# A change to a kernel

A Trainium2 kernel in raw Bass. Each change is traced through the code before it is run; then its result is given, and at the end why.

## The inputs

From the reference program:

~~~python
D_MODEL = 1024
BATCH = 1
SEQ = 1024
DEPTH = 2
DEC_BATCH = 1
DEC_SEQ = 64
PAST_LEN = 1024
CHUNK = 64
D_MIX = D_MODEL
A_WIDTH = D_MIX // 2
A_BLOCKS = 8
A_BLOCK_W = A_WIDTH // A_BLOCKS
CONV_W = 4
LRU_C = 8.0
B_HEAD_DIM = 64
B_WIDTH = D_MIX // 4
B_HEADS = B_WIDTH // B_HEAD_DIM
IDX_HEADS = 8
IDX_DIM = 32
TOPK_MAX = 256
C_HALF = 32
C_HEAD_DIM = 2 * C_HALF
C_WIDTH = D_MIX // 4
C_HEADS = C_WIDTH // C_HEAD_DIM
Q_BLOCK = 128
EPS = 1e-6
IN_SIZES = (A_WIDTH, A_WIDTH, B_WIDTH, B_WIDTH, B_WIDTH, B_WIDTH, IDX_HEADS * IDX_DIM, IDX_DIM, IDX_HEADS,
            C_WIDTH, C_WIDTH, C_WIDTH, C_WIDTH)
D_IN = sum(IN_SIZES)
kernel_name = 'hybrid_rglru_dsa_diffattn_stream_step'
~~~

The reference program's inputs, by name, type and shape:

~~~text
x_prompt: float32 [1, 1024, 1024]
x_sample: float32 [1, 64, 1024]
cache_a_conv: float32 [2, 1, 3, 512]
state_a_h: float32 [2, 1, 512]
cache_b_k: float32 [2, 1, 1024, 4, 64]
cache_b_v: float32 [2, 1, 1024, 4, 64]
cache_b_kidx: float32 [2, 1, 1024, 32]
cache_c_k: float32 [2, 1, 1024, 4, 64]
cache_c_v: float32 [2, 1, 1024, 4, 64]
norm_pre: float32 [2, 1024]
norm_post: float32 [2, 1024]
w_in: float32 [2, 1024, 3368]
w_out: float32 [2, 1024, 1024]
a_conv_w: float32 [2, 4, 512]
a_conv_b: float32 [2, 512]
a_rg_w: float32 [2, 8, 64, 64]
a_rg_b: float32 [2, 512]
a_in_w: float32 [2, 8, 64, 64]
a_in_b: float32 [2, 512]
a_lambda: float32 [2, 512]
c_lam_q1: float32 [2, 32]
c_lam_k1: float32 [2, 32]
c_lam_q2: float32 [2, 32]
c_lam_k2: float32 [2, 32]
c_subln: float32 [2, 64]
~~~

## The kernel

This version passes the check below. Parts that the changes do not touch are left out, as marked.

~~~python
import concourse.bass as bass
from concourse import mybir
from contextlib import ExitStack
DEPTH = 2
P = 128
DM = 1024
KT = DM // P
NPR, NSA = 1024, 64
N = NPR + NSA
NT = 9
SAMPLE = NT - 1
PAST = 1024
AW = 512
AJ = AW // P
TAPS = 4
AXW = (TAPS - 1) + NPR + (TAPS - 1) + NSA
ACW = AXW - (TAPS - 1)
AS0 = NPR + TAPS - 1
HB, DB = 4, 64
HC, DC = 4, 64
CHALF = 32
HI, DI = 8, 32
TOPK = 256
EPS = 1e-6
LRU_C = 8.0
BW = 256
UW = 256
BANK = 512
LOWEST = -3.4028234663852886e38
MASKED = -1e30
UNITS = ["iq", "ik", "ax0", "ax1", "ag0", "ag1", "ck", "cq", "bk", "bq", "bv", "bg", "cv", "cg"]
RING = 2
SIDE = [("iq", 0, 0), ("iq", 1, 0)] + [("ax0", s, p) for p in range(3) for s in range(2)]
SIDE += [("ax1", s, p) for p in range(2) for s in range(2)]
SIDE_STEPS = [(m, k, k + 1) for m, j in enumerate(SIDE) if j[2] < 2 for k in range(8)]
SIDE_STEPS += [(m, 0, 8) for m, j in enumerate(SIDE) if j[2] == 2]
SIDE_STEPS.sort()
SIDE_LAST = [max(n for n, z in enumerate(SIDE_STEPS) if z[0] == m) for m in range(len(SIDE))]
XB = 4
C_CONVW, C_CONVB, C_RB, C_IB, C_LAM, C_BUF, C_H0 = 0, 16, 20, 24, 28, 32, 44
C_GPRE, C_INIT, C_LAMV, C_SUB = 48, 56, 58, 58 + 4 * CHALF
C_N = C_SUB + DC
def rows(t):
    return P if t < SAMPLE else NSA
def width(t):
    return P * (t + 1) if t < SAMPLE else PAST + NSA
def pieces(w):
    return [(c, min(BANK, w - c)) for c in range(0, w, BANK)]
def even_pieces(w):
    n = -(-w // BANK)
    assert w % (2 * n) == 0 or w == PAST + NSA
    return [(c, BANK * i, min(-(-w // n) + -(-w // n) % 2, w - c)) for i, c in
            enumerate(range(0, w, -(-w // n) + -(-w // n) % 2))]
SCORED = [t for t in range(NT) if width(t) > TOPK]
SC0, _at = {}, 0
for _t in SCORED:
    SC0[_t] = _at
    _at += width(_t)
SCW = _at
IXW = SCW // 2 + N
ORDER = [2, SAMPLE, 3, 0, 1, 4, 5, 6, 7]
BITS = 31
SPLITS = [8, 8, BITS - 16]
FIRST_PROJ = 3
BACKLOG = 4
YTR = 2
def schedule():
    units = [(t, kind, h) for t in ORDER for kind in "CB" for h in range(4)]
    steps = []
    per = 8
    waiting = []
    finish = []
    def qk(i):
        return [("qk", i, m) for m in range(2 if units[i][1] == "C" else 1)]
    def some_proj():
        if not waiting:
            return []
        n, q = waiting.pop(0)
        return [("proj", n, q)] + ([("square", n)] if q == 3 else [])
    steps += qk(0)
    for i, (t, kind, h) in enumerate(units):
        nk = -(-width(t) // P)
        groups = [("tr", i, g) for g in range(-(-nk // 4))]
        nxt = qk(i + 1) if i + 1 < len(units) else []
        fill = []
        if i >= per * (ORDER.index(SAMPLE) + 1) + FIRST_PROJ and (kind == "C" or len(waiting) > BACKLOG):
            fill = some_proj()
        steps += nxt[:1]
        pv = [("pv", i - 1)] if i else []
        if len(groups) == 1:
            steps += pv
        if finish:
            steps.append(("rows", finish.pop(0)))
        steps += nxt[1:] + fill + groups[:1]
        if fill and fill[-1][0] == "square":
            finish.append(fill[-1][1])
        if len(groups) > 1:
# ... lines 98 to 113 left out
ATT, STEPS = schedule()
SLOTJOBS = [("xt", t) for t in range(NT)] + [("fm", "iq", 0), ("fm", "iq", 1), ("fm", "ik", 0), ("iw",)]
# ... lines 116 to 121 left out
MIDDLE = [("fm", u, s) for u in UNITS[3:6] for s in range(2)]
# ... lines 123 to 126 left out
TMG = [(0, 4), (4, 8), (8, 9)]
SLOTJOBS += [("tm", u, g) for u in UNITS[10:] for g in range(len(TMG))]
SLOTJOBS += [s for s in STEPS if s[0] == "qk"]
SLOT = {k: n for n, k in enumerate(SLOTJOBS)}
UNIT_END = {u: ("fm", u, 1) for u in UNITS[:10]} | {u: ("tm", u, 2) for u in UNITS[10:]} | {"ik": ("iw",)}
MAPS = [s for s in STEPS if s[0] == "qk"]
TJOB = {k: n for n, k in enumerate([s for s in STEPS if s[0] in ("tr", "ytr")])}
def groups_of(i):
    return -(-(-(-width(ATT[i][0]) // P)) // 4)
def build(nc, x0, w_in, acst, gate_w, npost, w_out, ckT, kidxT, vcache,
          y, o_k, o_ik, o_v, o_conv, o_h):
    f32, bf16, i32, u16 = mybir.dt.float32, mybir.dt.bfloat16, mybir.dt.int32, mybir.dt.uint16
    ALU = mybir.AluOpType
    ACT = mybir.ActivationFunctionType
    X = mybir.AxisListType.X
    ctx = ExitStack()
    with ctx:
        f32r = mybir.dt.float32r
        room = [nc.sbuf_base]
        def region(name, cols):
            at = (room[0] + 31) // 32 * 32
            room[0] = at + 4 * cols
            return nc.alloc_sbuf_tensor_at(name, [P, cols], f32, offset=at), at
        def rounded(name, cols, at):
            return nc.alloc_sbuf_tensor_at(name, [P, cols], f32r, offset=at)
        def sb(name, cols, dt=f32):
            at = (room[0] + 31) // 32 * 32
            room[0] = at + cols * (2 if dt == bf16 else 4)
            return nc.alloc_sbuf_tensor_at(name, [P, cols], dt, offset=at)
# ... lines 156 to 161 left out
        r_sc, at_sc = region("r_sc", SCW)
# ... lines 163 to 166 left out
        cst = sb("cst", C_N)
        ident = sb("ident", P)
        diagm = sb("diagm", P, bf16)
        chunk = sb("chunk", P, bf16)
# ... lines 171 to 175 left out
        smi = sb("smi", 32, i32)
        xnT = r_xn[:, :].rearrange("p (k n) -> p k n", k=KT)
        kTc = r_xn[:, 0:4 * PAST].rearrange("p (c n) -> p c n", c=4)
        vc = r_xn[:, 4 * PAST:8 * PAST].rearrange("p (k n) -> p k n", k=8)
        wo = r_xn[:, 0:KT * DM].rearrange("p (k n) -> p k n", k=KT)
        qk = r_qk[:, :].rearrange("p (c n) -> p c n", c=8)
        QK0 = {"ck": 0, "cq": 2, "bk": 4, "bq": 6}
# ... lines 183 to 186 left out
        xsq = r_vg[:, 2 * XB * DM:(2 * XB + 1) * DM]
        rl = [r_vg[:, b * N:(b + 1) * N] for b in range(2)]
        ac = [r_vg[:, j * ACW:(j + 1) * ACW] for j in range(AJ)]
        tw = [r_vg[:, (AJ + j) * ACW:(AJ + j + 1) * ACW] for j in range(AJ)]
        tall = r_vg[:, AJ * ACW:2 * AJ * ACW]
        ax = [r_ax[:, j * AXW:(j + 1) * AXW] for j in range(AJ)]
        yTb = r_ax[:, 0:4 * N].rearrange("p (c n) -> p c n", c=4)
        ag = r_ag[:, :].rearrange("p (j n) -> p j n", j=AJ)
        iks = rounded("iks", N, at_ix)
        ikcs = rounded("ikcs", PAST, at_ix + 4 * N)
        ikf = r_ix[:, N + PAST:2 * N + PAST]
        ikc = r_sc[:, SCW - PAST:SCW]
        iqs = [rounded("iqs%d" % b, HI * P, at_vg + 4 * (2 * N + b * HI * P)) for b in range(2)]
        iqp = [rounded("iq_" + b, 2 * N, at_vg + 4 * (2 * N + 2 * HI * P + n * 2 * N)) for n, b in enumerate(("hi", "lo"))]
        iq3 = [a[:, :].rearrange("p (c n) -> p c n", c=2) for a in iqp]
        iqs4 = [a[:, :].rearrange("p (g c n) -> p g c n", g=4, c=2) for a in iqs]
        qpc = r_ix[:, SCW // 2:SCW // 2 + 8 * P].rearrange("p (h m c n) -> p h m c n", h=2, m=2, c=2)
        qpb = r_sc[:, 4 * N:4 * N + 4 * P].rearrange("p (h c n) -> p h c n", h=2, c=2)
        ixh = r_ix[:, :].bitcast(bf16)
        unsel = {t: ixh[:, SC0[t]:SC0[t] + width(t)] for t in SCORED}
        eqs = ixh[:, SCW:SCW + N]
        eqn = r_ix[:, :].bitcast(u16)[:, SCW + N:SCW + 2 * N]
        sc = {t: r_sc[:, SC0[t]:SC0[t] + width(t)] for t in SCORED}
        ex = [r_sc[:, b * N:(b + 1) * N] for b in range(4)]
        ring = [r_w[:, b * KT * UW:(b + 1) * KT * UW].rearrange("p (k n) -> p k n", k=KT) for b in range(RING)]
        pT = [r_w[:, b * NT * P:(b + 1) * NT * P].rearrange("p (k n) -> p k n", k=NT) for b in range(2)]
        yt = [r_w[:, 2 * NT * P + b * 512:2 * NT * P + (b + 1) * 512] for b in range(2)]
# ... lines 214 to 219 left out
        ssx, rsx = sm[:, 0:NT], sm[:, 16:16 + NT]
        iw = sm[:, 32:32 + NT * HI].rearrange("p (t h) -> p t h", t=NT)
        cnt, need = sm[:, 104:111], sm[:, 112:119]
        bitf = sm[:, 120:121]
# ... lines 224 to 240 left out
        ps = ctx.enter_context(nc.psum_tensor("ps", [P, 8 * BANK], f32))
# ... lines 242 to 245 left out
        SEMS = []
        def sem(name):
            s = ctx.enter_context(nc.semaphore(name))
            SEMS.append(s)
            return s
        filled = [sem("filled_a"), sem("filled_b")]
# ... lines 252 to 255 left out
        mix_filled, mix_drained = sem("mix_filled"), sem("mix_drained")
        x_in = [sem("x_in%d" % b) for b in range(XB)]
        cst_in, wg_zero, wg_in = sem("cst_in"), sem("wg_zero"), sem("wg_in")
        w_ready = [sem("w_ready0"), sem("w_ready1")]
        ikc_in = sem("ikc_in")
        ss_ready, rs_ready, xs_ready = sem("ss_ready"), sem("rs_ready"), sem("xs_ready")
        rl_used = sem("rl_used")
        pads = sem("pads")
        conv_done, cvl_done = sem("conv_done"), sem("cvl_done")
        sp_e, sp_ready = sem("sp_e"), sem("sp_ready")
        dve_step, pool_step = sem("dve_step"), sem("pool_step")
        tanh_ready, ez_ready, ez1_ready = sem("tanh_ready"), sem("ez_ready"), sem("ez1_ready")
        ikf_ready, high_ready, kc_high, kc_low = sem("ikf_ready"), sem("high_ready"), sem("kc_high"), sem("kc_low")
        qc_ready, qb_ready, qp_zero = sem("qc_ready"), sem("qb_ready"), sem("qp_zero")
        decay_done, gx_done = sem("decay_done"), sem("gx_done")
        m2_ready, root_ready = sem("m2_ready"), sem("root_ready")
        u_ready, h_ready, ya_ready = sem("u_ready"), sem("h_ready"), sem("ya_ready")
        hl_ready = sem("hl_ready")
        sel_ready = sem("sel_ready")
        lam_s, lam_e, lam_ready = sem("lam_s"), sem("lam_e"), sem("lam_ready")
        negm_ready, comb_ready = sem("negm_ready"), sem("comb_ready")
        yh_ready, y_ready = sem("yh_ready"), sem("y_ready")
        yT_ready = sem("yT_ready")
        sso_ready, rso_ready, res_ready = sem("sso_ready"), sem("rso_ready"), sem("res_ready")
        xres_in = sem("xres_in")
        kc_in, wo_in, gpost_in = sem("kc_in"), sem("wo_in"), sem("gpost_in")
        stored, y_stored, ik_stored = sem("stored"), sem("y_stored"), sem("ik_stored")
        setup = ctx.enter_context(nc.semaphore("setup"))
        copied = [ctx.enter_context(nc.semaphore("copied%d" % t)) for t in range(NT)]
        with nc.Block() as block:
            @block.sync
            def _(sp):
                for t in range(NT):
                    sp.dma_start(y[P * t:P * t + rows(t), :], x0[P * t:P * t + rows(t), :]).then_inc(copied[t], 16)
            @block.vector
            def _(dve):
                dve.wait_ge(setup, 4)
                idr = r_xn[:, 0:P]
                nc.vector.tensor_copy(idr, ident[:, :]).then_inc(setup, 1)
                dve.wait_ge(setup, 5)
                fold = r_xn[:, P:P + DI]
                nc.vector.tensor_tensor(fold, idr[:, 0:DI], idr[:, DI:2 * DI], ALU.add).then_inc(setup, 1)
                dve.wait_ge(setup, 6)
                nc.vector.tensor_tensor(fold, fold, idr[:, 2 * DI:3 * DI], ALU.add).then_inc(setup, 1)
                dve.wait_ge(setup, 7)
                nc.vector.tensor_tensor(fold, fold, idr[:, 3 * DI:4 * DI], ALU.add).then_inc(setup, 1)
                dve.wait_ge(setup, 8)
                for n, m in enumerate((selh, sell)):
                    nc.vector.memset(m[:, :].bitcast(f32), 0.0).then_inc(setup, 1)
                    dve.wait_ge(setup, 9 + 3 * n)
                    for g in (n, n + 2):
                        nc.vector.tensor_copy(m[:, DI * g:DI * (g + 1)], fold).then_inc(setup, 1)
            @block.gpsimd
            def _(pool):
                nc.gpsimd.memset(ident[:, :], 0.0).then_inc(setup, 1)
                nc.gpsimd.memset(diagm[:, :], 0.0).then_inc(setup, 1)
                nc.gpsimd.memset(mhalf[:, :], -0.5)
                nc.gpsimd.memset(chunk[:, :], 0.0).then_inc(setup, 1)
                pool.wait_ge(setup, 3)
                nc.gpsimd.memset(chunk[0:64, 64:128], 1.0)
                nc.gpsimd.affine_select(out=ident[:, :], in_=ident[:, :], compare_op=ALU.not_equal, fill=1.0,
                                        base=0, pattern=[[-1, P]], channel_multiplier=1).then_inc(setup, 1)
                nc.gpsimd.affine_select(out=diagm[:, :], in_=diagm[:, :], compare_op=ALU.not_equal, fill=MASKED,
                                        base=0, pattern=[[-1, P]], channel_multiplier=1)
        def side_bank(job):
            n = SIDE.index(job)
            return ps[:, (6 + n % 2) * BANK:(7 + n % 2) * BANK]
        def on_slot(key, w=3 * BANK, r=P):
            slot = slot_ap[SLOT[key] % 2][0:r, :]
            if key[0] == "qk" and ATT[key[1]][0] != SAMPLE and SLOT[key] % 2:
                slot = slot[:, BANK:]
            return slot[:, 0:min(w, slot.shape[1])]
        def wait_filled(eng, key):
            n = SLOT[key]
            eng.wait_ge(filled[n % 2], n // 2 + 1)
        def wait_drained(eng, key):
            n = SLOT[key]
            eng.wait_ge(drained[n % 2], n // 2 + 1)
        def drains(ins, key):
            return ins.then_inc(drained[SLOT[key] % 2], 1)
        def tokens_ready(eng):
            wait_drained(eng, ("tm", UNITS[-1], 1))
            wait_drained(eng, ("tm", UNITS[-1], 2))
        def sample_v(kt, kind, h):
            col = {"B": 0, "C": 2}[kind] * BW + DB * h
            if kt < PAST // P:
                return vc[:, kt, (0 if kind == "B" else BW) + DB * h:(0 if kind == "B" else BW) + DB * (h + 1)], P
            return vg[0:NSA, SAMPLE, col:col + DB], NSA
# ... lines 344 to 392 left out
        with nc.Fori(0, DEPTH) as layer:
            with nc.Block() as block:
                @block.sync
                def _(sp):
                    def load_x(t):
                        r0 = P * t
                        if t >= XB:
                            sp.wait_ge(xs_ready, t - XB + 1)
                        sp.wait_ge(copied[t], 16)
                        sp.dma_start(xt[t % XB][0:rows(t), :], y[r0:r0 + rows(t), :]).then_inc(x_in[t % XB], 16)
                    def load_unit(u):
                        if u >= RING and UNITS[u - RING] == "ax0":
                            sp.wait_ge(side_filled, SIDE.index(("ax0", 1, 2)) + 1)
                        elif u >= RING:
                            wait_filled(sp, UNIT_END[UNITS[u - RING]])
                        sp.dma_start(ring[u % RING], w_in[layer, u]).then_inc(w_ready[u % RING], 16)
# ... lines 409 to 415 left out
                    for g in range(4):
                        sp.dma_start(ikc[DI * g:DI * (g + 1), :], kidxT[layer]).then_inc(ikc_in, 16)
                    sp.wait_ge(wg_zero, 1)
                    for half in range(2):
# ... lines 420 to 423 left out
                    load_unit(2)
                    sp.wait_ge(ikf_ready, 1)
                    sp.dma_start(o_ik[layer], ikf[0:DI, :]).then_inc(ik_stored, 16)
                    for u in range(3, len(UNITS)):
                        load_unit(u)
# ... lines 429 to 440 left out
                    for n, c in enumerate((0, 2)):
                        sp.dma_start(o_v[layer, n, 0:NPR].rearrange("(t p) n -> p t n", p=P),
                                     vg[:, 0:SAMPLE, c * BW:(c + 1) * BW]).then_inc(stored, 16)
                        sp.dma_start(o_v[layer, n, NPR:N], vg[0:NSA, SAMPLE, c * BW:(c + 1) * BW]).then_inc(stored, 16)
                    last = max(i for i, (t, _, _) in enumerate(ATT) if t == SAMPLE)
                    def finish(n):
                        t = ORDER[n]
                        r, r0 = rows(t), P * t
                        if n >= 1:
                            sp.wait_ge(res_ready, n)
                        sp.dma_start(xres[0:r, :], y[r0:r0 + r, :]).then_inc(xres_in, 16)
                    def store(n):
                        t = ORDER[n]
                        r, r0 = rows(t), P * t
                        sp.wait_ge(res_ready, n + 1)
                        sp.dma_start(y[r0:r0 + r, :], res[0:r, :]).then_inc(y_stored, 16)
# ... lines 457 to 467 left out
                def _(pool):
                    steps = [0]
                    def link(ins):
                        steps[0] += 1
                        ins.then_inc(pool_step, 1)
                        pool.wait_ge(pool_step, steps[0])
# ... lines 474 to 502 left out
                    for j in range(AJ):
# ... lines 504 to 508 left out
                        nc.gpsimd.tensor_tensor(ag[:, j, NPR:N], ag[:, j, NPR:N], tw[j][:, AS0:ACW],
                                                ALU.mult).then_inc(ya_ready, 1)
                    pool.wait_ge(sel_ready, len(SCORED))
                    nc.gpsimd.memset(qpc, 0.0)
                    nc.gpsimd.memset(qpb, 0.0).then_inc(qp_zero, 1)
# ... lines 514 to 516 left out
                    def pad_c(n):
                        t, r = ORDER[n], rows(ORDER[n])
                        if n:
                            wait_filled(pool, ("qk", 8 * n - 5, 1))
                        for g in range(4):
                            rg = slice(CHALF * g, CHALF * (g + 1))
                            ins = nc.gpsimd.tensor_copy(qpc[rg, g // 2, g % 2, :, 0:r],
                                                        qk[rg, QK0["cq"]:QK0["cq"] + 2, P * t:P * t + r])
                            if g < 3:
                                link(ins)
                        ins.then_inc(qc_ready, 1)
                        pool.wait_ge(qc_ready, n + 1)
                    def pad_b(n):
                        t, r = ORDER[n], rows(ORDER[n])
                        if n:
                            wait_filled(pool, ("qk", 8 * n - 1, 0))
                        for g in range(2):
                            rg = slice(DB * g, DB * (g + 1))
                            ins = nc.gpsimd.tensor_copy(qpb[rg, g, :, 0:r],
                                                        qk[rg, QK0["bq"]:QK0["bq"] + 2, P * t:P * t + r])
                            if g < 1:
                                link(ins)
                        ins.then_inc(qb_ready, 1)
                        pool.wait_ge(qb_ready, n + 1)
# ... lines 541 to 588 left out
                def _(act):
# ... lines 590 to 599 left out
                    act.wait_ge(sp_e, 1)
                    nc.scalar.activation(spt[:, 1, :], spt[:, 0, :], ACT.Exp, scale=-1.0).then_inc(sp_e, 1)
                    def evac_fm(u, s):
                        key = ("fm", u, s)
                        wait_filled(act, key)
                        src = on_slot(key, N)
                        if u == "iq":
                            act.wait_ge(side_filled, SIDE.index((u, s, 0)) + 1)
                            nc.scalar.activation(iq3[0][:, s, 0:BANK], side_bank((u, s, 0)), ACT.Copy)
                            nc.scalar.activation(iq3[0][:, s, BANK:N], src[:, BANK:N], ACT.Copy).then_inc(high_ready, 1)
                            return
                        if u == "ik":
                            nc.scalar.activation(ikf[0:DI, :], src[0:DI, :], ACT.Copy).then_inc(ikf_ready, 1)
                            nc.scalar.activation(iks[:, :], src, ACT.Copy).then_inc(high_ready, 1)
                            return
                        if u[:2] == "ax":
                            j = 2 * int(u[2]) + s
                            drains(nc.scalar.activation(ax[j][:, AXW - NSA:AXW], src[:, NPR:N], ACT.Copy), key)
                            return
                        elif u[:2] == "ag":
                            j = 2 * int(u[2]) + s
                            ins = nc.scalar.activation(ag[:, j, :], src, ACT.Silu)
                        else:
                            scale = {"cq": CHALF ** -0.5, "bq": DB ** -0.5}.get(u, 1.0)
                            ins = nc.scalar.activation(qk[:, QK0[u] + s, :], src, ACT.Copy, scale=scale)
                        drains(ins, key)
                    wait_drained(act, ("xt", NT - 2))
                    wait_drained(act, ("xt", NT - 1))
                    evac_fm("iq", 0)
                    evac_fm("iq", 1)
                    evac_fm("ik", 0)
                    wait_filled(act, ("iw",))
                    nc.scalar.activation(sm[:, 32:32 + SAMPLE * HI], on_slot(("iw",), SAMPLE * HI), ACT.Copy)
                    drains(nc.scalar.activation(sm[0:NSA, 32 + SAMPLE * HI:32 + NT * HI],
                                                on_slot(("iw",), NT * HI)[0:NSA, SAMPLE * HI:NT * HI], ACT.Copy),
                           ("iw",))
                    n = 0
                    def side_out(job):
                        u, s, p = job
                        act.wait_ge(side_filled, SIDE.index(job) + 1)
                        c0, cn = (TAPS - 1 + BANK * p, BANK) if p < 2 else (AXW - NSA, NSA)
                        nc.scalar.activation(ax[2 * int(u[2]) + s][:, c0:c0 + cn], side_bank(job)[:, 0:cn], ACT.Copy)\
                          .then_inc(side_drained, 1)
                    first_step = 2 * KT + SAMPLE
                    def stack_out(t, half):
                        key = ("iqs", t, half)
                        r = rows(t)
                        wait_filled(act, key)
                        if t in SCORED[2:] and half == 0:
                            wait_filled(act, ("ix", SCORED[SCORED.index(t) - 2], HI - 1))
                        src = on_slot(key).rearrange("p (g n) -> p g n", g=3)[:, 0:2, 0:2 * r]\
                            .rearrange("p g (c n) -> p g c n", c=2)
                        drains(nc.scalar.activation(iqs4[SCORED.index(t) % 2][:, 2 * half:2 * half + 2, :, 0:r], src,
                                                    ACT.Copy), key)
                    for t in SCORED:
                        if t == SCORED[0]:
                            stack_out(t, 0)
                            stack_out(t, 1)
                        for h in range(HI):
# ... lines 659 to 664 left out
                            cn = pcs[0][2]
                            same = sum(1 for z in pcs if z[2] == cn)
                            src = on_slot(key, 3 * BANK, r).rearrange("p (b n) -> p b n", b=3)[:, 0:same, 0:cn]
                            dst = rl[n % 2][0:r, 0:same * cn].rearrange("p (b n) -> p b n", b=same)
                            scale = (DI ** -0.5) * (HI ** -0.5)
                            ins = nc.scalar.activation(dst, src, ACT.Relu, scale=scale)
                            if same < len(pcs):
                                c0, b0, cn = pcs[-1]
                                ins = nc.scalar.activation(rl[n % 2][0:r, c0:w], on_slot(key, b0 + cn, r)[:, b0:],
                                                           ACT.Relu, scale=scale)
                            drains(ins, key)
                            n += 1
                            if first_step + n - 2 in SIDE_LAST:
                                side_out(SIDE[SIDE_LAST.index(first_step + n - 2)])
                            if h in (3, 5) and t != SCORED[-1]:
                                stack_out(SCORED[SCORED.index(t) + 1], h // 4)
                    for m in range(len(SIDE)):
                        if SIDE_LAST[m] >= first_step + n - 1:
                            side_out(SIDE[m])
                    def gates(j):
                        b = 2 * (j % 2)
                        for g, dst in enumerate((tw[b], tw[b + 1])):
                            key = ("ga", j, g)
                            if j >= 2:
                                act.wait_ge(decay_done if g == 0 else gx_done, j - 1)
                            wait_filled(act, key)
                            bias = cst[:, (C_RB, C_IB)[g] + j:(C_RB, C_IB)[g] + j + 1]
                            drains(nc.scalar.activation(dst, on_slot(key, ACW), ACT.Sigmoid, bias=bias), key)
                        if j == 0:
                            act.wait_ge(sp_ready, 1)
# ... lines 695 to 709 left out
                    for u in UNITS[10:]:
                        for g, (t0, t1) in enumerate(TMG):
# ... lines 712 to 720 left out
                            drains(nc.scalar.activation(vg[0:r, t0:t1, c:c + BW], src, fn), key)
                    act.wait_ge(sel_ready, len(SCORED))
                    nmap = 0
                    for s in STEPS:
# ... lines 725 to 740 left out
                        elif s[0] == "ytr":
# ... lines 742 to 745 left out
                            src = tbank.rearrange("p (c n) -> p c n", c=4)[:, :, 0:r]
                            nc.scalar.activation(yTb[:, :, P * t:P * t + r], src, ACT.Copy).then_inc(t_drained, 1)
                        elif s[0] == "square":
                            n = s[1]
# ... lines 750 to 758 left out
                def _(dve):
                    steps = [0]
                    def link(ins):
                        steps[0] += 1
                        ins.then_inc(dve_step, 1)
                        dve.wait_ge(dve_step, steps[0])
# ... lines 765 to 774 left out
                    def scale_x(t):
                        r = rows(t)
                        dve.wait_ge(rs_ready, t + 1)
                        if t >= XB:
                            wait_filled(dve, ("xt", t - XB))
                        vec.tensor_scalar(xs[t % XB][0:r, :], xt[t % XB][0:r, :], rsx[0:r, t:t + 1], None,
                                          ALU.mult).then_inc(xs_ready, 1)
# ... lines 782 to 806 left out
                    vec.tensor_scalar(sp4, acc, LRU_C / 2, None, ALU.mult).then_inc(sp_ready, 1)
                    half = slice(64, P)
                    dve.wait_ge(ikc_in, 64)
                    vec.tensor_copy(ikcs[:, :], ikc).then_inc(kc_high, 1)
                    dve.wait_ge(kc_high, 1)
                    vec.tensor_tensor(ikcs[half, :], ikc[half, :], ikcs[half, :].bitcast(f32), ALU.subtract)\
                       .then_inc(kc_low, 1)
                    for n, (u, c) in enumerate((("iq", 0), ("iq", 1), ("ik", 0))):
                        key = ("fm", u, c)
                        dve.wait_ge(high_ready, n + 1)
                        src = on_slot(key, N)
                        if u == "iq":
                            high = iq3[0][:, c, :].bitcast(f32)
                            vec.tensor_tensor(iq3[1][:, c, 0:BANK], side_bank((u, c, 0)), high[:, 0:BANK],
                                              ALU.subtract).then_inc(side_drained, 1)
                            ins = vec.tensor_tensor(iq3[1][:, c, BANK:N], src[:, BANK:N], high[:, BANK:N],
                                                    ALU.subtract)
                        else:
                            ins = vec.tensor_tensor(iks[half, :], src[half, :], iks[half, :].bitcast(f32), ALU.subtract)
                        drains(ins, key)
                    for j in range(AJ):
                        vec.memset(ax[j][:, 0:3], 0.0)
                        ins = vec.tensor_copy(ax[j][:, 3 + NPR:6 + NPR], cst[:, C_BUF + 3 * j:C_BUF + 3 * j + 3])
                    ins.then_inc(pads, 1)
                    vec.memset(cnt, 0.0)
                    vec.memset(den, 1.0)
                    wait_drained(dve, ("iw",))
                    n = 0
                    for t in SCORED:
                        r, w = rows(t), width(t)
                        for h in range(HI):
                            wait_drained(dve, ("ix", t, h))
                            src = rl[n % 2][0:r, 0:w]
                            if h == 0:
                                ins = vec.tensor_scalar(sc[t][0:r, :], src, iw[0:r, t, 0:1], None, ALU.mult)
                            else:
                                dve.wait_ge(rl_used, n)
                                ins = vec.scalar_tensor_tensor(sc[t][0:r, :], src, iw[0:r, t, h:h + 1], sc[t][0:r, :],
                                                               ALU.mult, ALU.add)
                            ins.then_inc(rl_used, 1)
                            n += 1
                    dve.wait_ge(rl_used, n)
                    for t in SCORED:
                        if t != SAMPLE:
                            vec.memset(sc[t][0:64, width(t) - 64:width(t)], LOWEST)
                    def count(bound, last_inc):
                        for c, t in enumerate(SCORED):
                            b = bound if isinstance(bound, float) else bound[0:rows(t), c:c + 1]
                            ins = vec.tensor_scalar(unsel[t][0:rows(t), :], sc[t][0:rows(t), :], b, None,
                                                    ALU.is_ge, ALU.add, accum_out=cnt[0:rows(t), c:c + 1])
                        return ins
# ... lines 858 to 976 left out
                def _(pe):
                    def wait_free(key):
                        n = SLOT[key]
                        if n >= 2:
                            pe.wait_ge(drained[n % 2], n // 2)
                    def fills(ins, key):
                        ins.then_inc(filled[SLOT[key] % 2], 1)
                    def unit_in(u):
                        n = UNITS.index(u)
                        pe.wait_ge(w_ready[n % RING], 16 * (n // RING + 1))
                        return ring[n % RING]
                    def side_step(step):
                        m, k0, k1 = SIDE_STEPS[step]
                        u, s, p = SIDE[m]
                        w = ring[UNITS.index(u) % RING]
                        if k0 == 0:
                            unit_in(u)
                            if m >= 2:
                                pe.wait_ge(side_drained, m - 1)
                        cn = min(BANK, N - BANK * p)
                        for k in range(k0, k1):
                            ins = nc.tensor.matmul(side_bank(SIDE[m])[:, 0:cn], w[:, k, P * s:P * (s + 1)],
                                                   xnT[:, k, BANK * p:BANK * p + cn], start=(k == 0), stop=(k == KT - 1))
                        if k1 == KT:
                            ins.then_inc(side_filled, 1)
                    nside = 0
                    for t in range(NT):
# ... lines 1004 to 1006 left out
                        pe.wait_ge(xs_ready, t + 1)
                        for k in range(KT):
                            ins = nc.tensor.transpose(on_slot(key)[:, P * k:P * k + r], xs[t % XB][0:r, P * k:P * (k + 1)],
                                                      ident[0:r, 0:r])
                        fills(ins, key)
                        if t >= 4:
                            if t == 4:
                                wait_drained(pe, ("xt", 2))
                                wait_drained(pe, ("xt", 3))
                            for _ in range(3 if t < SAMPLE else 2 * KT - nside):
                                side_step(nside)
                                nside += 1
                    def channels(u, s):
                        key = ("fm", u, s)
                        w = unit_in(u)
                        wait_free(key)
                        for c0, cn in pieces(N):
                            if (u, s, c0 // BANK) in SIDE:
                                continue
                            for k in range(KT):
                                ins = nc.tensor.matmul(on_slot(key)[:, c0:c0 + cn], w[:, k, P * s:P * (s + 1)],
                                                       xnT[:, k, c0:c0 + cn], start=(k == 0), stop=(k == KT - 1))
                        fills(ins, key)
                    wait_drained(pe, ("xt", NT - 2))
                    wait_drained(pe, ("xt", NT - 1))
                    channels("iq", 0)
                    channels("iq", 1)
                    channels("ik", 0)
                    w = unit_in("ik")
                    wait_free(("iw",))
                    for t in range(NT):
                        for k in range(KT):
                            ins = nc.tensor.matmul(on_slot(("iw",))[0:rows(t), HI * t:HI * (t + 1)],
                                                   xnT[:, k, P * t:P * t + rows(t)], w[:, k, P:P + HI],
                                                   start=(k == 0), stop=(k == KT - 1))
                        if t < SAMPLE:
                            side_step(nside)
                            nside += 1
                    fills(ins, ("iw",))
                    def stack(t, half):
                        key = ("iqs", t, half)
                        r = rows(t)
                        wait_free(key)
                        for g in (2 * half, 2 * half + 1):
                            rg = slice(DI * g, DI * (g + 1))
                            b0 = BANK * (g % 2)
                            for n, m in enumerate((selh, sell)):
                                ins = nc.tensor.matmul(on_slot(key)[:, b0:b0 + 2 * r], m[rg, :],
                                                       iq3[n][rg, :, P * t:P * t + r], start=(n == 0), stop=(n == 1))
                        fills(ins, key)
                    pe.wait_ge(setup, 14)
                    for key in (("fm", "iq", 0), ("fm", "iq", 1), ("fm", "ik", 0)):
                        wait_drained(pe, key)
                    pe.wait_ge(kc_low, 1)
                    for t in SCORED:
                        r, w = rows(t), width(t)
                        if t == SCORED[0]:
                            stack(t, 0)
                            stack(t, 1)
                        wait_drained(pe, ("iqs", t, 0))
                        wait_drained(pe, ("iqs", t, 1))
                        for h in range(HI):
                            key = ("ix", t, h)
                            wait_free(key)
                            q = iqs4[SCORED.index(t) % 2][:, h % 4, h // 4, :]
                            for c0, b0, cn in even_pieces(w):
                                parts = [(c0, cn)]
                                if t == SAMPLE and c0 < PAST < c0 + cn:
                                    parts = [(c0, PAST - c0), (PAST, c0 + cn - PAST)]
                                for k0, kn in parts:
                                    if t < SAMPLE:
                                        keys = iks[:, k0:k0 + kn]
                                    elif k0 < PAST:
                                        keys = ikcs[:, k0:k0 + kn]
                                    else:
                                        keys = iks[:, NPR + k0 - PAST:NPR + k0 - PAST + kn]
                                    o = b0 + k0 - c0
                                    ins = nc.tensor.matmul(on_slot(key)[:, o:o + kn], q, keys, start=True, stop=True)
                            fills(ins, key)
                            if nside < len(SIDE_STEPS):
                                side_step(nside)
                                nside += 1
                            if h in (3, 5) and t != SCORED[-1]:
                                stack(SCORED[SCORED.index(t) + 1], h // 4)
                    while nside < len(SIDE_STEPS):
                        side_step(nside)
                        nside += 1
                    for key in MIDDLE:
                        if key[0] == "fm":
                            channels(key[1], key[2])
                            continue
                        j, g = key[1:]
                        if j == 0 and g == 0:
                            pe.wait_ge(wg_in, 32)
                        if g == 0:
                            pe.wait_ge(conv_done, j + 1)
                        wait_free(key)
                        for c0, cn in pieces(ACW):
                            ins = nc.tensor.matmul(on_slot(key)[:, c0:c0 + cn], wg[:, j, g, :],
                                                   ac[j][:, c0:c0 + cn], start=True, stop=True)
                        fills(ins, key)
                    for u in UNITS[10:]:
                        w = unit_in(u)
                        for g, (t0, t1) in enumerate(TMG):
                            key = ("tm", u, g)
                            wait_free(key)
                            for t in range(t0, t1):
                                for k in range(KT):
                                    ins = nc.tensor.matmul(
                                        on_slot(key)[0:rows(t), BW * (t - t0):BW * (t - t0 + 1)],
# ... lines 1117 to 1122 left out
                    for s in STEPS:
                        if s[0] == "qk":
# ... lines 1125 to 1139 left out
                            if masked is not None:
                                pe.wait_ge(sel_ready, SCORED.index(t) + 1)
                            parts = pieces(w)
                            if t < SAMPLE and masked is None:
# ... lines 1144 to 1202 left out
                        elif s[0] == "proj":
# ... lines 1204 to 1218 left out
                            for k in range(k0, k0 + KT // 2):
                                yk = ag[:, k, :] if k < AJ else yTb[:, k - AJ, :]
                                ins = nc.tensor.matmul(mixb[0:r, part // 2, :],
                                                       yk[:, P * t:P * t + r], wo[:, k, c0:c0 + BANK],
                                                       start=(k == 0), stop=(k == KT - 1))
                            if part == 3:
                                ins.then_inc(mix_filled, 1)
# ... lines 1226 to 1228 left out
def kernel(x_prompt, x_sample, cache_a_conv, state_a_h, cache_b_k, cache_b_v, cache_b_kidx, cache_c_k, cache_c_v,
           norm_pre, norm_post, w_in, w_out, a_conv_w, a_conv_b, a_rg_w, a_rg_b, a_in_w, a_in_b, a_lambda,
           c_lam_q1, c_lam_k1, c_lam_q2, c_lam_k2, c_subln):
    import math
    import numpy as np
    import concourse.bacc as bacc
    from concourse.bass_utils import run_bass_kernel_spmd
    L = DEPTH
    f = np.float32
    col = {}
    at = 0
    for name, n in (("ax0", 256), ("ax1", 256), ("ag0", 256), ("ag1", 256), ("bq", 256), ("bk", 256), ("bv", 256),
                    ("bg", 256), ("iq", 256), ("ik", 32), ("iw", 8), ("cq", 256), ("ck", 256), ("cv", 256), ("cg", 256)):
        col[name] = (at, n)
        at += n
    w = np.asarray(w_in).reshape(L, KT, P, at).transpose(0, 2, 1, 3)
    def cols(name):
        a, n = col[name]
        return w[..., a:a + n]
    units = []
    for u in UNITS:
        if u == "ik":
            fill = np.zeros((L, P, KT, UW - P - HI), f)
            units.append(np.concatenate([cols("ik")] * 4 + [cols("iw"), fill], axis=-1))
        else:
            units.append(cols(u))
    w_units = np.stack(units, axis=1)
    def channels(a, n):
        return np.asarray(a).reshape(L, n, AJ, P).transpose(0, 3, 1, 2)
    buf = np.asarray(cache_a_conv).reshape(L, 3, AJ, P).transpose(0, 3, 2, 1)
    init = np.array([[0.8 - 0.6 * math.exp(-0.3 * l), 1.0 - (0.8 - 0.6 * math.exp(-0.3 * l))] for l in range(L)], f)
    lamv = np.concatenate([np.asarray(a) for a in (c_lam_q1, c_lam_k1, c_lam_q2, c_lam_k2)], axis=1)
    acst = np.concatenate([
        channels(a_conv_w, 4).reshape(L, P, 16), channels(a_conv_b, 1).reshape(L, P, 4),
        channels(a_rg_b, 1).reshape(L, P, 4), channels(a_in_b, 1).reshape(L, P, 4),
        channels(a_lambda, 1).reshape(L, P, 4), buf.reshape(L, P, 12), channels(state_a_h, 1).reshape(L, P, 4),
        np.asarray(norm_pre).reshape(L, KT, P).transpose(0, 2, 1),
        np.broadcast_to(init[:, None, :], (L, P, 2)), np.broadcast_to(lamv[:, None, :], (L, P, 4 * CHALF)),
        np.broadcast_to(np.asarray(c_subln)[:, None, :], (L, P, DC))], axis=-1)
    gate_w = np.stack([np.asarray(a_rg_w), np.asarray(a_in_w)], axis=2)
    gate_w = gate_w.reshape(L, AJ, 2, 2, 64, 64).transpose(0, 2, 4, 1, 3, 5)
    def heads_first(a):
        return np.asarray(a).reshape(L, PAST, 2, P).transpose(0, 3, 2, 1)
    arrays = {
        "x0": np.concatenate([np.asarray(x_prompt)[0], np.asarray(x_sample)[0]], axis=0),
        "w_in": w_units,
        "acst": acst,
        "gate_w": gate_w,
        "npost": np.broadcast_to(np.asarray(norm_post)[:, None, :], (L, P, DM)),
        "w_out": np.asarray(w_out).reshape(L, KT, P, DM).transpose(0, 2, 1, 3),
        "ckT": np.concatenate([heads_first(cache_b_k), heads_first(cache_c_k)], axis=2),
        "kidxT": np.asarray(cache_b_kidx).reshape(L, PAST, DI).transpose(0, 2, 1),
        "vcache": np.concatenate([np.asarray(cache_b_v).reshape(L, 8, P, BW),
                                  np.asarray(cache_c_v).reshape(L, 8, P, BW)], axis=-1).transpose(0, 2, 1, 3),
    }
    arrays = {n: np.ascontiguousarray(a) for n, a in arrays.items()}
# ... lines 1285 to 1287 left out
    args = [nc.dram_tensor(n, a.shape, mybir.dt.float32, kind="ExternalInput").ap() for n, a in arrays.items()]
    args += [nc.dram_tensor(n, s, mybir.dt.float32, kind="ExternalOutput").ap() for n, s in outs.items()]
# ... lines 1290 to 1298 left out
    def group(g):
        s = slice(0, NPR) if g == 0 else slice(NPR, N)
        return [c(o_conv[g]), c(o_h[g]), c(o_k[0][:, None, s]), c(o_v[0][:, None, s]), c(o_ik[:, None, s]),
                c(o_k[1][:, None, s]), c(o_v[1][:, None, s])]
    return tuple([c(y[None, 0:NPR]), c(y[None, NPR:N])] + group(0) + group(1))
~~~

## The check

Each version is built for the chip and then run in the instruction-level simulator with its race detector on. The run must end, and the outputs must be finite and agree with the reference within bounds. A version can fail by a data race, a semaphore race, a deadlock, NaN or inf, wrong values, a read of memory that it has not written, or a refusal by the build. The simulator fills memory that was never written with NaN and refuses most reads of bytes that still belong to an earlier tile. The race detector takes semaphore waits and drains, with what follows from them, as order. Queue order serves between TensorE's matmuls and transposes, except in the row-tile case below; on another engine it does not order a compute instruction's write after an earlier compute instruction's read, whatever the distance. It also counts as data races, when nothing orders them, two engines on one PSUM bank and 32-partition quadrant, reads included; two matmuls from different row tiles of one tiling mode into one bank and quadrant; and two Pool instructions in which different Q7 cores both read or both write the same 16 partitions, the cores being counted from each operand's start partition. A wait on an engine's compute instruction covers its earlier compute instructions. Most reads of SBUF or PSUM bytes last written under another tensor's name are refused, padding included.

## Change 1, to the kernel above

~~~diff
--- before.py
+++ after.py
@@ -35,6 +35,7 @@
 SIDE_STEPS = [(m, k, k + 1) for m, j in enumerate(SIDE) if j[2] < 2 for k in range(8)]
 SIDE_STEPS += [(m, 0, 8) for m, j in enumerate(SIDE) if j[2] == 2]
 SIDE_STEPS.sort()
+IW_STEPS = 5
 SIDE_LAST = [max(n for n, z in enumerate(SIDE_STEPS) if z[0] == m) for m in range(len(SIDE))]
 XB = 4
 C_CONVW, C_CONVB, C_RB, C_IB, C_LAM, C_BUF, C_H0 = 0, 16, 20, 24, 28, 32, 44
@@ -60,7 +61,7 @@
 IXW = SCW // 2 + N
 ORDER = [2, SAMPLE, 3, 0, 1, 4, 5, 6, 7]
 BITS = 31
-SPLITS = [8, 8, BITS - 16]
+SPLITS = [6, 10, BITS - 16]
 FIRST_PROJ = 3
 BACKLOG = 4
 YTR = 2
@@ -196,6 +197,8 @@
         ikcs = rounded("ikcs", PAST, at_ix + 4 * N)
         ikf = r_ix[:, N + PAST:2 * N + PAST]
         ikc = r_sc[:, SCW - PAST:SCW]
+        iwT = r_sc[:, SCW - PAST - N:SCW - PAST]
+        IW = slice(3 * DI, 3 * DI + HI)
         iqs = [rounded("iqs%d" % b, HI * P, at_vg + 4 * (2 * N + b * HI * P)) for b in range(2)]
         iqp = [rounded("iq_" + b, 2 * N, at_vg + 4 * (2 * N + 2 * HI * P + n * 2 * N)) for n, b in enumerate(("hi", "lo"))]
         iq3 = [a[:, :].rearrange("p (c n) -> p c n", c=2) for a in iqp]
@@ -265,7 +268,7 @@
         sp_e, sp_ready = sem("sp_e"), sem("sp_ready")
         dve_step, pool_step = sem("dve_step"), sem("pool_step")
         tanh_ready, ez_ready, ez1_ready = sem("tanh_ready"), sem("ez_ready"), sem("ez1_ready")
-        ikf_ready, high_ready, kc_high, kc_low = sem("ikf_ready"), sem("high_ready"), sem("kc_high"), sem("kc_low")
+        ikf_ready, iwT_ready, high_ready, kc_high, kc_low = sem("ikf_ready"), sem("iwT_ready"), sem("high_ready"), sem("kc_high"), sem("kc_low")
         qc_ready, qb_ready, qp_zero = sem("qc_ready"), sem("qb_ready"), sem("qp_zero")
         decay_done, gx_done = sem("decay_done"), sem("gx_done")
         m2_ready, root_ready = sem("m2_ready"), sem("root_ready")
@@ -609,8 +612,9 @@
                             nc.scalar.activation(iq3[0][:, s, BANK:N], src[:, BANK:N], ACT.Copy).then_inc(high_ready, 1)
                             return
                         if u == "ik":
+                            nc.scalar.activation(iwT[IW, :], src[IW, :], ACT.Copy).then_inc(iwT_ready, 1)
+                            nc.scalar.activation(iks[:, :], src, ACT.Copy).then_inc(high_ready, 1)
                             nc.scalar.activation(ikf[0:DI, :], src[0:DI, :], ACT.Copy).then_inc(ikf_ready, 1)
-                            nc.scalar.activation(iks[:, :], src, ACT.Copy).then_inc(high_ready, 1)
                             return
                         if u[:2] == "ax":
                             j = 2 * int(u[2]) + s
@@ -640,7 +644,7 @@
                         c0, cn = (TAPS - 1 + BANK * p, BANK) if p < 2 else (AXW - NSA, NSA)
                         nc.scalar.activation(ax[2 * int(u[2]) + s][:, c0:c0 + cn], side_bank(job)[:, 0:cn], ACT.Copy)\
                           .then_inc(side_drained, 1)
-                    first_step = 2 * KT + SAMPLE
+                    first_step = 2 * KT + IW_STEPS
                     def stack_out(t, half):
                         key = ("iqs", t, half)
                         r = rows(t)
@@ -674,7 +678,7 @@
                                                            ACT.Relu, scale=scale)
                             drains(ins, key)
                             n += 1
-                            if first_step + n - 2 in SIDE_LAST:
+                            if n >= 2 and first_step + n - 2 in SIDE_LAST:
                                 side_out(SIDE[SIDE_LAST.index(first_step + n - 2)])
                             if h in (3, 5) and t != SCORED[-1]:
                                 stack_out(SCORED[SCORED.index(t) + 1], h // 4)
@@ -822,6 +826,7 @@
                             ins = vec.tensor_tensor(iq3[1][:, c, BANK:N], src[:, BANK:N], high[:, BANK:N],
                                                     ALU.subtract)
                         else:
+                            dve.wait_ge(ikf_ready, 1)
                             ins = vec.tensor_tensor(iks[half, :], src[half, :], iks[half, :].bitcast(f32), ALU.subtract)
                         drains(ins, key)
                     for j in range(AJ):
@@ -1032,16 +1037,14 @@
                     channels("iq", 0)
                     channels("iq", 1)
                     channels("ik", 0)
-                    w = unit_in("ik")
+                    for _ in range(IW_STEPS):
+                        side_step(nside)
+                        nside += 1
                     wait_free(("iw",))
+                    pe.wait_ge(iwT_ready, 1)
                     for t in range(NT):
-                        for k in range(KT):
-                            ins = nc.tensor.matmul(on_slot(("iw",))[0:rows(t), HI * t:HI * (t + 1)],
-                                                   xnT[:, k, P * t:P * t + rows(t)], w[:, k, P:P + HI],
-                                                   start=(k == 0), stop=(k == KT - 1))
-                        if t < SAMPLE:
-                            side_step(nside)
-                            nside += 1
+                        ins = nc.tensor.transpose(on_slot(("iw",))[0:rows(t), HI * t:HI * (t + 1)],
+                                                  iwT[IW, P * t:P * t + rows(t)], ident[IW, IW])
                     fills(ins, ("iw",))
                     def stack(t, half):
                         key = ("iqs", t, half)
@@ -1068,18 +1071,18 @@
                         for h in range(HI):
                             key = ("ix", t, h)
                             wait_free(key)
-                            q = iqs4[SCORED.index(t) % 2][:, h % 4, h // 4, :]
+                            q = iqs4[SCORED.index(t) % 2][0:3 * DI, h % 4, h // 4, :]
                             for c0, b0, cn in even_pieces(w):
                                 parts = [(c0, cn)]
                                 if t == SAMPLE and c0 < PAST < c0 + cn:
                                     parts = [(c0, PAST - c0), (PAST, c0 + cn - PAST)]
                                 for k0, kn in parts:
                                     if t < SAMPLE:
-                                        keys = iks[:, k0:k0 + kn]
+                                        keys = iks[0:3 * DI, k0:k0 + kn]
                                     elif k0 < PAST:
-                                        keys = ikcs[:, k0:k0 + kn]
+                                        keys = ikcs[0:3 * DI, k0:k0 + kn]
                                     else:
-                                        keys = iks[:, NPR + k0 - PAST:NPR + k0 - PAST + kn]
+                                        keys = iks[0:3 * DI, NPR + k0 - PAST:NPR + k0 - PAST + kn]
                                     o = b0 + k0 - c0
                                     ins = nc.tensor.matmul(on_slot(key)[:, o:o + kn], q, keys, start=True, stop=True)
                             fills(ins, key)
@@ -1248,8 +1251,8 @@
     units = []
     for u in UNITS:
         if u == "ik":
-            fill = np.zeros((L, P, KT, UW - P - HI), f)
-            units.append(np.concatenate([cols("ik")] * 4 + [cols("iw"), fill], axis=-1))
+            fill = np.zeros((L, P, KT, UW - 3 * DI - HI), f)
+            units.append(np.concatenate([cols("ik")] * 3 + [cols("iw"), fill], axis=-1))
         else:
             units.append(cols(u))
     w_units = np.stack(units, axis=1)
~~~

### Trace

1. Hunks in order.
 - `IW_STEPS = 5`: a new constant.
 - `SPLITS` goes from [8, 8, 15] to [6, 10, 15].
 - `iwT` is a view of `r_sc`, and `IW` is partitions 96 to 103.
 - `iwT_ready` is a new semaphore.
 - ACT's "ik" evacuation writes iwT, iks, then ikf.
 - `first_step` goes from 24 to 21.
 - `n >= 2` is added as a guard on `side_out`.
 - DVE gains a wait on `ikf_ready` before the low part of iks.
 - PE runs five side steps, then nine transposes in place of the iw matmuls. One `unit_in("ik")` is removed.
 - The index matmuls contract over 96 partitions instead of 128.
 - The host's "ik" unit holds three copies of ik, then iw, then zeros.

2. Host layout. The columns are 3·32 = 96 of ik, 8 of iw and a fill of 256−96−8 = 152, total 256 = UW. `channels("ik", 0)` takes `w[:, k, 0:128]`, so PSUM rows 0-95 hold ik three times, rows 96-103 hold iw and rows 104-127 hold zeros. "ik" is not in SIDE, so all three pieces (512, 512, 64) are computed. Every row ACT reads is written.

3. Where does iwT lie? The widths for t = 2..8 are 384, 512, 640, 768, 896, 1024, 1088, so SCW = 5312. iwT is columns 3200 to 4288, and ikc is 4288 to 5312: disjoint. sc[7] is 3200 to 4224 and sc[8] starts at 4224, so both overlap iwT. DVE writes sc only after `wait_drained(dve, ("iw",))`. That drain is ACT's, after `wait_filled(act, ("iw",))`, which the last transpose raises. The overwrite is therefore after the PE reads. ex[2] and ex[3] also overlap iwT, but they belong to the attention phase, ordered later by `sel_ready` in this layer. The previous layer lies in another Block instance. iwT is a view of `r_sc`, so the tensor name matches, and all N columns of its 8 partitions are written before the read.

4. Legality of the transposes. The input is `iwT[96:104, 128t : 128t+rows]`, the identity is `ident[96:104, 96:104]` and the output is [rows, 8] fp32 in PSUM. The Trainium skill's TensorE page puts row tiles at 0/32/64/96, and 8 rows fit in the last. The diagonal block of ident is a true 8×8 identity. The outputs are columns 8t..8t+8 of one bank, up to 72. A start flag clears bits, not data (the PSUM page), and nothing accumulates there. For t = 8 the input columns are 1024 to 1088 and the output has 64 rows, which matches ACT's `[0:NSA, ...]` read.

5. Row tiles into one bank? The iw job is slot number 12, so parity 0, bank 0, row tile 96. The job list is partly left out, but any later parity-0 job goes through `wait_free`, needing iw drained. All nine transposes share one row tile, and side steps use banks 6 and 7. No unordered pair of row tiles is left.

6. Waits for iw. `wait_free(("iw",))` needs drained[0] ≥ 6: xt 0, 2, 4, 6, 8 and iq 1. `pe.wait_ge(iwT_ready, 1)` follows ACT's first copy, which needs only the ik fill. ACT cannot be waiting for iw at that point, since `evac_fm("ik", 0)` comes first. No cycle forms.

7. Bank sharing between ACT and DVE. `high_ready` now fires before ACT's ikf copy, which still reads the ik slot. Can DVE's subtraction read the same banks at once? `dve.wait_ge(ikf_ready, 1)` closes it: ikf is the last of the three ACT reads. SP waits on the same count for `o_ik`. Both ikf_ready and iwT_ready come from `sem()`, and each has one increment per layer.

8. The five early side steps. After the xt loop nside is 12 + 4 = 16. Steps 16 to 20 are k = 0..4 of m = 2 ("ax0", 0, 0). Step 16 needs w_ready[0] ≥ 32 from `load_unit(2)`, which waits for fm iq 1, already filled by PE, and stands before SP's ikf wait. It also needs side_drained ≥ 1, DVE's read of bank 6. Both can arrive.

9. The ring. iq is ring 0, ik ring 1, ax0 ring 0. `load_unit(3)` waits for ("iw",) filled, later than all ik reads. The removed `unit_in` was a repeat of the one in `channels`.

10. Side bookkeeping. SIDE_LAST is 7, 15, 23, 31, 39, 47, 48, 49, 57, 65, 73, 81. Index job i now runs step 21+i. ACT's test after n jobs names step 19+n, run by PE with job n−2.
 - First: n = 1 names 20, not an end; the guard changes nothing. n = 4 outputs m = 2. PE's m = 4 starts at step 32 (i = 11) and needs side_drained 3: two from DVE, one from m = 2.
 - Middle: step 49 (i = 28) needs 6, reached by m = 5 (last 47) output at n = 28, after job 27. Step 50 (i = 29) needs 7, from m = 6 at n = 29, after job 28. Both jobs are filled earlier on PE, and the stack at i = 27 also precedes step 49.
 - Last: 56 jobs reach step 76 and the while loop runs 77 to 81. ACT's tail takes SIDE_LAST ≥ 76, so m = 11 alone; 73 was output at n = 54. Every side job is output once and in order.

11. Could side_drained ≥ 2 be met by ACT instead of DVE? ACT's first increment follows an index job, and PE filled those only after waiting for both iq drains. Order holds.

12. Contraction over 96. `selh` fills groups 0 and 2, `sell` groups 1 and 3, so q is high, low, high, low. Keys are high, high in rows 0-63 and low in rows 64-95. The kept products are hh, lh (q low by k high) and hl. Only low×low goes, a second-order rounding term. Rows 96-127 of iks now hold iw parts, but `[0:3 * DI]` excludes them from q, iks and ikcs alike. Both operands start at partition 0 with 96 rows, which match.

13. iw precision. The projection uses the same xnT and unit weights. The copy to iwT is fp32 in `r_sc`, and the transpose against an identity does not mix values. Selection could move only at near ties.

14. SPLITS. The sum stays 31 and the first two entries still sum to 16. The search that uses them is left out, so nothing in the printed lines settles this one.

15. Weighing. No fault follows from the printed lines. The riskiest new access is DVE's read of the ik banks beside ACT's ikf copy, closed by `dve.wait_ge(ikf_ready, 1)`. Next is iwT under sc[7], closed by `wait_drained(dve, ("iw",))`. Residual risk lies in SPLITS and the dropped low×low term. The forecast is a pass.

Verdict before the run: it passes the check (chance of passing: 82 in 100).

### Result

The version passed the check.

## Why change 1 passed

A near version failed with a data race:

~~~text
PsumBankConflict: PSUM bank conflict (core 0): PE WRITE(ps) and the earlier Activation READ(ps) both use PSUM bank 3, partitions 0-31, and nothing orders them: the earlier instruction is Activation instruction #18 and engine PE is only synchronized with Activation instructions through #17.
Prior Instruction I-845 : ACT Activation out=[dt.float32@r_ix_54_set+2112:[[3744, 32], [1, 1088]]] in=[dt.float32@ps_set+1536:[[4096, 32], [1, 1088]], 0, 1, 0] func=ActivationFunctionType.Copy  update:S[ikf_ready]++1
[cut]
~~~

From that version to this one:

~~~diff
--- before.py
+++ after.py
@@ -827,7 +827,6 @@
                                                     ALU.subtract)
                         else:
+                            dve.wait_ge(ikf_ready, 1)
                             ins = vec.tensor_tensor(iks[half, :], src[half, :], iks[half, :].bitcast(f32), ALU.subtract)
-                        if u == "ik":
-                            dve.wait_ge(ikf_ready, 1)
                         drains(ins, key)
                     for j in range(AJ):
~~~

The easiest place to break was the "ik" slot. This change moves the `ikf` copy behind the `iks` copy, so `high_ready` no longer covers ACT's last read of that slot. In the earlier kernel the order was `ikf` first, then `iks` with `high_ready`, and that protected it.

Now `dve.wait_ge(ikf_ready, 1)` stands before the `tensor_tensor`, and `drains(ins, key)` hangs the drain on that same instruction. The slot is therefore given back only after all three ACT reads.

In the near version the wait followed the `tensor_tensor`, although it stood above `drains`. The increment belongs to `ins`, so a later wait does not hold it. PE then knew of Activation only through #17, the `iks` copy, while #18, the read with `update:S[ikf_ready]++1`, still used bank 3. "ik" is job 11 (parity 1) and the message puts its slot at `ps_set+1536`, which is bank 3. The PE writer is likely the first `stack`, the next odd job. The message does not name it, and that part of the job list is left out.

The same line also puts DVE's read after ACT's `ikf` read, but that pair needs no order: DVE reads partitions 64-127 and the `ikf` copy reads partitions 0-31, which are different quadrants. The rule comes from the message and the PSUM page: two engines on one bank and quadrant need an order.

On a chip. No chip run of this version is shown, and a pass in the simulator leaves that open.

The trace in hindsight. The forecast was right. Step 7 decided it: it saw that `high_ready` fires before the `ikf` copy and quoted the wait that closes this. It named only DVE's read beside ACT's, and there it is wrong, as is step 15 in calling that the riskiest access: `src[half, :]` and `src[0:DI, :]` lie in different quadrants, so those two reads cannot conflict. The same line also holds back the drain that lets PE rewrite the bank, the pair that the near version's message shows.

Step 12 is false in a detail: "Rows 96-127 of iks now hold iw parts"; iw fills only rows 96-103, and rows 104-127 come from zero weights, as step 2 has it. The index matmuls read neither.

The recounted side steps, the offset 3200 and the 56 jobs agree with the code. Step 14 rested on left-out lines and step 5 partly so. The run settles the doubts on `SPLITS` and the dropped low×low product for this check.

To carry over. When copies out of a PSUM slot are reordered and the drain increment is carried by another engine than the last reader's, check that the instruction carrying the drain increment is issued after a wait covering the last reader. A wait placed after that instruction does not hold back its increment, even if it stands before the `then_inc` call.
